# A change to a kernel

A Trainium2 kernel in Tile. Each change is traced through the code before it is run; then its result is given, and at the end why.

## The inputs

From the reference program:

~~~python
D_MODEL = 1024
BATCH = 1
SEQ = 256
DEPTH = 2
GRID_W = 64
CTX_LEN = 256
CONV_DIM = 256
CONV_GROUPS = 4
CONV_K = 3
POOL_DIM = 256
POOL_WINDOWS = (2, 4, 8, 16)
N_POOL = 4
POOL_GROUP_DIM = POOL_DIM // N_POOL
HEAD_DIM = 64
GQA_HEADS = 4
GQA_KV_HEADS = 2
GQA_DIM = GQA_HEADS * HEAD_DIM
GQA_SCALE = HEAD_DIM ** -0.5
MLA_HEADS = 4
MLA_NOPE_DIM = 64
MLA_ROPE_DIM = 32
MLA_QK_DIM = MLA_NOPE_DIM + MLA_ROPE_DIM
MLA_V_DIM = 64
MLA_Q_RANK = 256
MLA_KV_RANK = 128
MLA_DIM = MLA_HEADS * MLA_V_DIM
MLA_SCALE = MLA_QK_DIM ** -0.5
IN_LAYOUT = (("conv", 3 * CONV_DIM), ("pool", POOL_DIM), ("gqa_q", GQA_HEADS * HEAD_DIM),
             ("gqa_kv", 2 * GQA_KV_HEADS * HEAD_DIM), ("mla_q", MLA_Q_RANK), ("mla_kv", MLA_KV_RANK),
             ("mla_kr", MLA_ROPE_DIM))
D_IN = 3 * CONV_DIM + POOL_DIM + GQA_HEADS * HEAD_DIM + 2 * GQA_KV_HEADS * HEAD_DIM + MLA_Q_RANK + MLA_KV_RANK + MLA_ROPE_DIM
D_MIX = CONV_DIM + POOL_DIM + GQA_DIM + MLA_DIM
TOP_K = 2
~~~

The reference program's inputs, by name, type and shape:

~~~text
x: float32 [1, 256, 1024]
c: float32 [1, 1024]
ctx: float32 [1, 256, 1024]
c_ctx: float32 [1024]
w_mod: float32 [2, 1024, 6144]
b_mod: float32 [2, 6144]
norm1: float32 [2, 1024]
norm2: float32 [2, 1024]
w_in: float32 [2, 1024, 1952]
conv_w: float32 [2, 3, 256]
w_pool: float32 [2, 4, 64, 64]
pool_scale: float32 [2, 256]
gqa_q_norm: float32 [2, 64]
gqa_k_norm: float32 [2, 64]
mla_q_norm: float32 [2, 256]
mla_kv_norm: float32 [2, 128]
mla_w_uq: float32 [2, 256, 384]
mla_w_uk: float32 [2, 128, 256]
mla_w_uv: float32 [2, 128, 256]
mla_qk_q_norm: float32 [2, 96]
mla_qk_k_norm: float32 [2, 96]
w_out: float32 [2, 1024, 1024]
w_router: float32 [1024, 16]
b_router: float32 [16]
w_gate: float32 [2, 16, 1024, 1024]
w_up: float32 [2, 16, 1024, 1024]
w_down: float32 [2, 16, 1024, 1024]
~~~

## The kernel

This version passes the check below. Parts that the changes do not touch are left out, as marked.

~~~python
from contextlib import ExitStack
import numpy as np
import concourse.bass as bass
import concourse.tile as tile
from concourse import mybir
from concourse.bass import ds
from concourse._compat import with_exitstack
F32 = mybir.dt.float32
I32 = mybir.dt.int32
FR = mybir.dt.float32r
BF = mybir.dt.bfloat16
AF = mybir.ActivationFunctionType
ALU = mybir.AluOpType
AX = mybir.AxisListType
PSUM = bass.MemoryType.PSUM
ET = mybir.EngineType
D = 1024
EPS = 1e-6
GRID_W = 64
NE = 16
UNIT = 4096
NU = 11
BIG = 1e30
MAGIC = float(0x5F3759DF - 2 ** 31)
C_ID = 0
C_TRI = 128
C_IT = 256
C_GC, C_GS, C_MC, C_MS = 384, 448, 512, 544
C_RC = 576
C_E16 = 1088
C_E4 = 1104
C_II = 1108
C_AV = 1124
C_SW = 1132
C_PG = 1140
C_DT = 1144
C_W = 1400
def const_table():
    return np.stack([const_layer(0), const_layer(1)])
def const_layer(layer):
    c = np.zeros((128, C_W), np.float32)
    p = np.arange(128)
    c[:, C_ID:C_ID + 128] = np.eye(128, dtype=np.float32)
    c[:, C_TRI:C_TRI + 128] = (p[:, None] < p[None, :])
    c[:, C_IT:C_IT + 128] = -(p % (64 if layer else 32))[None, :]
    tok = np.arange(256)
    row = (tok // GRID_W).astype(np.float32)
    col = (tok % GRID_W).astype(np.float32)
    for rot, oc, os_ in ((64, C_GC, C_GS), (32, C_MC, C_MS)):
        n = rot // 4
        inv = np.power(np.float32(10000.0), -np.arange(n, dtype=np.float32) / np.float32(n)).astype(np.float32)
        ang = np.concatenate([row[:, None] * inv, col[:, None] * inv], axis=-1).astype(np.float32)
        for o, f in ((oc, np.cos), (os_, np.sin)):
            t = f(ang).astype(np.float32).reshape(2, 128, rot // 2)
            c[:, o:o + rot] = t.transpose(1, 0, 2).reshape(128, rot)
    t = np.arange(256)
    for ch in range(2):
        for half in range(2):
            w = (2, 4, 8, 16)[2 * ch + half]
            cnt = np.clip(t + w // 2, 0, 256) - np.clip(t - w // 2, 0, 256)
            c[64 * half:64 * half + 64, C_RC + 256 * ch:C_RC + 256 * ch + 256] = (1.0 / cnt)[None, :]
    c[:, C_E16:C_E16 + 16] = (16 - np.arange(16))[None, :]
    c[:, C_E4:C_E4 + 4] = (4 - np.arange(4))[None, :]
    c[:, C_II:C_II + 16] = (64 if layer else 32) * np.arange(16)[None, :]
    for i in range(4):
        for k in range(2):
            c[:, C_AV + 2 * i + k] = 128 * i + p + 1 if layer else 2 * (128 * i + p) + k + 1
    c[:, C_SW:C_SW + 6] = 1.0 / 64
    c[:, C_SW + 6] = 1.0 / 256
    c[:, C_SW + 7] = 1.0 / 128
    c[:, C_PG] = p // 32
    c[:, C_PG + 1] = p // 32 - 4
    if layer:
        c[:, C_DT:C_DT + 256] = 1 + np.arange(256)[None, :]
    else:
        c[:, C_DT:C_DT + 256] = 4096 + 128 * np.arange(256)[None, :] + (p - p // 32 + 4)[:, None]
    return c
ROLES = [
# ... lines 79 to 83 left out
DEPTH = 4
@with_exitstack
def dit_moe_kernel(ctx: ExitStack, tc, x, c, cctx_tok, c_ctx, w_mod, b_mod, norm1, norm2, w_in, conv_w, w_pool,
# ... lines 87 to 89 left out
    V, S, PE, G, SP = nc.vector, nc.scalar, nc.tensor, nc.gpsimd, nc.sync
    pool = ctx.enter_context(tc.tile_pool(name="main", bufs=1))
    dram = ctx.enter_context(tc.tile_pool(name="dram", bufs=1, space=bass.MemoryType.DRAM))
    psum = ctx.enter_context(tc.tile_pool(name="psum", bufs=1, space=PSUM))
    units = [pool.tile([128, UNIT], F32, name=f"u{i}", tag=f"u{i}") for i in range(NU)]
    x0 = pool.tile([128, 2, D], F32, name="x0")
    x1 = [pool.tile([128, D], F32, name=f"x{k + 2}", tag=f"x{k + 2}") for k in range(2)]
    gen = [0]
    def fresh(u, dt):
        gen[0] += 1
        units[u] = pool.tile([128, UNIT], dt, name=f"u{u}_{gen[0]}", tag=f"u{u}")
        return units[u]
    def fresh_x(k, dt):
        gen[0] += 1
        x1[k] = pool.tile([128, D], dt, name=f"x{k + 2}_{gen[0]}", tag=f"x{k + 2}")
        return x1[k]
    def X(i):
        return x0[:, i] if i < 2 else x1[i - 2]
    ident = pool.tile([128, 128], F32, name="ident")
    st = pool.tile([128, 64], F32, name="st")
    ab = pool.tile([128, 2, 2, 8], F32, name="ab")
    W = pool.tile([128, 3712], F32, name="W")
    wuq = W[:, 2688:3456].rearrange("p (k n) -> p k n", k=2)
    m_dram = dram.tile([2, 2, 6 * D], F32, name="m_dram")
    h2d = dram.tile([512 * 4, 256], F32, name="h2d")
    yd = dram.tile([4096 + 256 * 128, 256], F32, name="yd")
    hd = dram.tile([16 * 128, 256], F32, name="hd")
    def bank(tag="b", name="ps"):
        return psum.tile([128, 512], F32, name=name, tag=tag, bufs={"b": 2, "c": 2, "t": 2, "o": 1, "mod": 1}[tag])
    turn = [0]
    def bank2(name="ps"):
        turn[0] += 1
        return bank("bc"[turn[0] % 2], name=name)
    def bcast_row(src, n):
        return bass.AP(tensor=src.tensor, offset=src.offset, ap=[[0, 128], [1, n]])
    def rsqrt(y, v, hv, t):
        V.tensor_scalar(t.bitcast(I32), v.bitcast(I32), 1, None, op0=ALU.logical_shift_right)
        V.tensor_scalar(y.bitcast(I32), t.bitcast(I32), -1.0, MAGIC, op0=ALU.mult, op1=ALU.add)
        V.tensor_scalar(hv, v, 0.5, None, op0=ALU.mult)
        for _ in range(3):
            V.tensor_tensor(t, y, y, op=ALU.mult)
            V.tensor_tensor(t, t, hv, op=ALU.mult)
            V.scalar_tensor_tensor(y, t, 1.5, y, op0=ALU.subtract, op1=ALU.mult)
    def rsqrt1(y, v, hv, t):
        V.tensor_scalar(t.bitcast(I32), v.bitcast(I32), 1, None, op0=ALU.logical_shift_right)
        V.tensor_scalar(y.bitcast(I32), t.bitcast(I32), -1.0, MAGIC, op0=ALU.mult, op1=ALU.add)
        V.tensor_scalar(hv, v, 0.5, None, op0=ALU.mult)
        for _ in range(3):
            V.scalar_tensor_tensor(t, y, hv, y, op0=ALU.mult, op1=ALU.mult)
            V.scalar_tensor_tensor(y, t, 1.5, y, op0=ALU.subtract, op1=ALU.mult)
    def stats(i, n=1):
        return st[:, i:i + n]
    ctx.enter_context(tc.manual_schedule(engines={ET.SP}))
    big = []
    def big_load(dst, src):
        i = SP.dma_start(dst, src)
        if len(big) >= DEPTH:
            tc.add_manual_dep(i.ins, big[-DEPTH].ins.name,
                              mybir.DependencyInfo(mybir.DependencyClass.Sync, mybir.DependencyReason.DATA),
                              reason="bounded number of loads in flight")
        big.append(i)
    def cond(craw, sc):
        SP.dma_start(craw[:, 0], c.rearrange("o (p j) -> p (o j)", j=8))
        SP.dma_start(craw[:, 1], c_ctx.rearrange("(p j) -> p j", j=8))
        V.memset(sc, 0.0)
        for v in range(2):
            S.activation(sc[:, :, v], craw[:, v], AF.Silu)
        return sc
    def cond_at(a, b):
        return cond(W[:, a:a + 16].rearrange("p (v j) -> p v j", v=2), W[:, b:b + 256].rearrange("p (j m) -> p j m", j=8))
    sc0 = cond_at(3328, 3456)
    S.dma_start(ident, cst[0, :, C_ID:C_ID + 128])
    def mod_range(L, cc, stage, ureg, sc, after=None):
        m = ureg[:, 0:512]
        nm = None if cc == 1 else ureg[:, 512:1024]
        for v in range(2):
            S.dma_start(m[v::32, :], b_mod[L, 2048 * cc:2048 * cc + 2048].rearrange("(g n) -> g n", g=4))
            if cc == 0:
                S.dma_start(nm[64 + v::32, :], norm1[L].rearrange("(h n) -> h n", h=2))
            elif cc == 2:
                S.dma_start(nm[v:64:32, :], norm2[L].rearrange("(h n) -> h n", h=2))
        ps = bank("mod", name="psm")
        for j in range(8):
            t = stage[j % len(stage)]
            big_load(t, w_mod[L, :, 2048 * cc:2048 * cc + 2048].rearrange("(p j) n -> p j n", j=8)[:, j])
            for g in range(4):
                PE.matmul(ps[32 * g:32 * g + 32, :], sc[:, j, :], t[:, 512 * g:512 * g + 512],
                          start=(j == 0), stop=(j == 7), tile_position=(0, 32 * g))
            if after is not None:
                after(j)
        V.tensor_tensor(m, ps, m, op=ALU.add)
        if cc == 0:
            V.scalar_tensor_tensor(m[64:128], m[64:128], 1.0, nm[64:128], op0=ALU.add, op1=ALU.mult)
            pc = bank("mod", name="pc")
            pick = ident.rearrange("p (q h n) -> p h q n", q=2, h=2)[:, :, :, 0:2]
            for j in range(4):
                PE.matmul(pc[:, 8 * j:8 * j + 8], m[:, 128 * j:128 * j + 128], pick, start=True, stop=True)
            V.tensor_copy(ab.rearrange("p q v (h j) -> p (q v) h j", h=2), pc[:, 0:32].rearrange("p (j h w) -> p w h j", h=2, w=4))
        else:
            if cc == 2:
                V.scalar_tensor_tensor(m[0:64], m[0:64], 1.0, nm[0:64], op0=ALU.add, op1=ALU.mult)
            for v in range(2):
                G.dma_start(m_dram[L, v, 2048 * cc:2048 * cc + 2048].rearrange("(g n) -> g n", g=4), m[v::32, :])
    def mod_bc(dst, L, v, q):
        G.dma_start(dst, bcast_row(m_dram[L, v, 1024 * q:1024 * q + 1024], 1024))
    def layer_consts(L):
        R = ROLES[L]
        SM = units[R["SM"]]
        o = [C_W]
        def sm(n):
            a = SM[:, o[0]:o[0] + n]
            o[0] += n
            assert o[0] <= UNIT
            return a
        k = {}
        CS = k["CS"] = SM[:, 0:C_W]
# ... lines 206 to 240 left out
        CS, gg, gm, Cg, Sg, Cm, Sm = (K[n] for n in ("CS", "gg", "gm", "Cg", "Sg", "Cm", "Sm"))
# ... lines 242 to 257 left out
    def load_win(L, which, h):
        R = ROLES[L]
        wv = w_in[L].rearrange("(j p) n -> p j n", p=128)
        lo = (1024 if which == "A" else 0) + 512 * h
        n = min(512, 1952 - lo)
        t = units[R[which][h]][:, 0:8 * n].rearrange("p (j n) -> p j n", j=8)
        for q in range(2):
            big_load(t[:, 4 * q:4 * q + 4], wv[:, 4 * q:4 * q + 4, lo:lo + n])
        return t
    def attn_layer(L, K, win_a, mid, prefetch, combine):
        last = L == 1
        R = ROLES[L]
        strm = [0, 0, 1, 1]
        CS = K["CS"]
        nlat = 1 if last else 2
        NQ = 256 * nlat
# ... lines 274 to 277 left out
        XH = [W[:, 0:1024], W[:, 1024:2048]]
        order = [0, 1] if last else [1, 0]
        def split(h, l, src, eng):
            i = S.copy(h, src)
            eng.tensor_tensor(l, src, h.bitcast(F32), op=ALU.subtract)
            return i
        wring, slot = [], [0]
        def set_ring(ts):
            wring[:] = [t.rearrange("p (q n) -> p q n", q=2) for t in ts]
        if last:
            t = fresh(R["B"][0], FR)
            set_ring([t[:, 1024 * k:1024 * k + 1024] for k in range(4)])
        def follow(i, before):
            if before is not None:
                tc.add_manual_dep(i.ins, before.ins.name,
                                  mybir.DependencyInfo(mybir.DependencyClass.NoSync, mybir.DependencyReason.SCHED_ONLY),
                                  reason="the first stream goes ahead")
        def wslot(src):
            k = slot[0] % len(wring)
            slot[0] += 1
            n = int(np.prod(src.shape[1:]))
            h, l = (wring[k][:, q, 0:n] for q in range(2))
            if len(src.shape) == 3:
                h, l = (a_.rearrange("p (j n) -> p j n", j=src.shape[1]) for a_ in (h, l))
            i = split(h, l, src, V)
            if last and slot[0] <= 4:
                follow(i, combine.after)
            return h, l
        early = []
        if last:
            early = [wslot(win_a[0][:, j, 0:512]) for j in range(3)]
        scaled = None
        for s in order:
            for i in (2 * s, 2 * s + 1):
                scr = combine(i)
                follow(S.activation(scr, X(i), AF.Square, accum_out=stats(i)), scaled)
                V.tensor_scalar(stats(4 + i), stats(i), 1.0 / D, EPS, op0=ALU.mult, op1=ALU.add)
            k = 2 * s
            rsqrt(stats(8 + k, 2), stats(4 + k, 2), stats(12 + k, 2), stats(16 + k, 2))
            for i in (2 * s, 2 * s + 1):
                S.activation(XH[i % 2], X(i), AF.Copy, scale=stats(8 + i))
            ts = slice(256 * s, 256 * s + 256)
            for jh in range(4):
                pt = bank("t", name="pt")
                for jj in range(2):
                    for i in range(2):
                        PE.transpose(pt[:, 256 * jj + 128 * i:256 * jj + 128 * i + 128], XH[i][:, 128 * (2 * jh + jj):128 * (2 * jh + jj) + 128], ident)
                for jj in range(2):
                    j = 2 * jh + jj
                    o_ = units[R["CT"]][:, 256 * j:256 * j + 256] if last else raw[:, j, ts]
                    src = pt[:, 256 * jj:256 * jj + 256]
                    if not last:
                        (S.copy if jj else V.tensor_copy)(o_, src)
                    else:
                        V.tensor_scalar(o_, src, ab[:, 1, s, j:j + 1], ab[:, 0, s, j:j + 1], op0=ALU.mult, op1=ALU.add)
                        scaled = split(HTh[:, j, ts], HTl[:, j, ts], o_, G)
        if not last:
            set_ring([fresh_x(k, FR) for k in range(2)])
            early = [wslot(win_a[0][:, j, 0:512]) for j in range(2)]
            for j in range(8):
                for s in order:
                    o_ = raw[:, j, 256 * s:256 * s + 256]
                    A, B = ab[:, 1, s, j:j + 1], ab[:, 0, s, j:j + 1]
# ... lines 341 to 344 left out
                split(HTh[:, j], HTl[:, j], raw[:, j], G)
        def mm3(ps, xh, xl, yh, yl, first, end):
            PE.matmul(ps, xh, yh, start=first, stop=False)
            PE.matmul(ps, xh, yl, start=False, stop=False)
            PE.matmul(ps, xl, yh, start=False, stop=end)
        if last:
            ZL = units[R["ZA"]][:, 0:2 * 928].rearrange("p (t n) -> p t n", t=2)
            ZC = units[R["ZA"]][:, 1856:1856 + 832].rearrange("p (t n) -> p t n", t=2)
        else:
            ZL = units[R["ZA"]][:, 0:4 * 928].rearrange("p (t n) -> p t n", t=4)
        def zp(s, a, b):
            if last and s == 1:
                lo = a - 256 if a < 512 else a - 512
                return ZC[:, 0:2, lo:lo + b - a]
            return ZL[:, 2 * s:2 * s + 2, a:b]
        def za(i, a, b):
            return zp(i // 2, a, b)[:, i % 2]
        QQ, KK = units[R["QQ"]], units[R["KK"]]
        QG = QQ[:, 0:2 * NQ].rearrange("p (k t) -> p k t", k=2)
        KG = QQ[:, 2 * NQ:2 * NQ + 512]
        QM = QQ[:, 2 * NQ + 512:6 * NQ + 512].rearrange("p (h t) -> p h t", h=4)
        if last:
            KM = QQ[:, 2048:4096].rearrange("p (h t) -> p h t", h=4)
            VM = units[R["ZA"]][:, 2688:3712].rearrange("p (t n) -> p t n", t=4)
        else:
            KM = KK[:, 0:2048].rearrange("p (h t) -> p h t", h=4)
            VM = KK[:, 2048:3072].rearrange("p (t n) -> p t n", t=4)
        PPu = units[R["PP"]]
        QKM = PPu[:, 0:1536].rearrange("p (t h d) -> p t h d", t=2, d=96)
        KM2 = PPu[:, 1536:3072].rearrange("p (t h d) -> p t h d", t=2, d=96)
        QN = PPu[:, 3072:3840].rearrange("p (t h d) -> p t h d", t=2, d=64)
        MT = W[:, 0:768].rearrange("p (k t c) -> p k t c", k=3, t=2)
        SQ = W[:, 768:1536].rearrange("p (t h d) -> p t h d", t=2, d=64)
# ... lines 378 to 380 left out
        def proj(tiles, seg, tags):
            kvonly = last and tiles[0] >= 2
            lo, hi = [(256, 512), (160, 416)][seg] if kvonly else [(0, 512), (0, 416)][seg]
            pss = [bank(t_) for t_ in tags]
            for j in range(8):
                wh, wl = early.pop(0) if early else wslot(win_a[seg][:, j, lo:hi])
                for i, ps in zip(tiles, pss):
                    ti = slice(128 * i, 128 * i + 128)
                    mm3(ps[:, 0:hi - lo], HTh[:, j, ti], HTl[:, j, ti], wh, wl, j == 0, j == 7)
            for i, ps in zip(tiles, pss):
                evac(i, seg, ps[:, 96:256] if kvonly and seg else ps)
# ... lines 392 to 532 left out
        TC = 256 * nlat
        ns = nlat
        CT = units[R["CT"]][:, 0:8 * TC].rearrange("p (k t) -> p k t", k=8)
        o = [8 * TC if last else 0]
        def cv(n):
            a = units[R["CV"]][:, o[0]:o[0] + n]
            o[0] += n
            return a
# ... lines 541 to 544 left out
        def sv(a):
            return a.rearrange("p (s t) -> p s t", s=ns)
# ... lines 547 to 549 left out
        def zt(ch):
            ps = bank("b")
            for jq in range(2):
                wh, wl = wslot(win_b[ch // 4][:, 4 * jq:4 * jq + 4, 128 * (ch % 4):128 * (ch % 4) + 128])
                for jj in range(4):
                    j = 4 * jq + jj
                    mm3(ps[:, 0:TC], wh[:, jj], wl[:, jj], HTh[:, j, 0:TC], HTl[:, j, 0:TC], j == 0, j == 7)
            return ps
        def v2(ps):
            return ps[:, 0:TC].rearrange("p (s t) -> p s t", s=ns)
# ... lines 560 to 595 left out
        for s0, nk in ([(0, 4)] if last else [(2, 2), (0, 4)]):
            NK = 128 * nk
            ksl = slice(128 * s0, 128 * s0 + NK)
            cq, ncq = pst[s0 // 2][:, 8], pst[s0 // 2][:, 9]
            for hp in range(4):
                po = bank("o", name="po")
                PTs = [PTb[(2 * hp + hh) % 4] for hh in range(2)]
                for hh in range(2):
                    h = 2 * hp + hh
                    pos = 2 * (h % 2) + h // 2 if h < 4 else h
                    for qt in range(2):
# ... lines 607 to 618 left out
                        P = Pb[n % 3][:, 0:NK]
# ... lines 620 to 670 left out
        for n, i in enumerate(ts):
# ... lines 672 to 686 left out
            ss, vv, rr = stats(i), stats(4 + i), stats(8 + i)
            S.activation((x1[0][:, 512:1024] if last else W[:, 2048:2560]).bitcast(BF), X(i), AF.Square, accum_out=ss)
            V.tensor_tensor(h2, X(i), A2[v], op=ALU.mult)
            for jh in range(2):
# ... lines 691 to 696 left out
            V.tensor_scalar(vv, ss, 1.0 / D, EPS, op0=ALU.mult, op1=ALU.add)
            rsqrt1(rr, vv, stats(12 + i), stats(16 + i))
            V.scalar_tensor_tensor(lg[:, n], plog[:, 16 * i:16 * i + 16], rr, lb[:, v], op0=ALU.mult, op1=ALU.add)
            def shift(before, i=i, h2=h2, rr=rr, v=v, n=n):
                V.scalar_tensor_tensor(h2, h2, rr, B2[v], op0=ALU.mult, op1=ALU.add)
                if not last:
                    S.dma_start(h2d[512 * i:512 * i + 512].rearrange("(p g) f -> p (g f)", g=4), h2)
            choose(n, lg[:, n], shift)
            if n == 1 and not last:
                prefetch(2)
        prefetch(4)
        r = finish(lambda: prefetch(5))
        hold.__exit__(None, None, None)
        return r
    def read_counts(cnt, most):
        return nc.values_load_multi_w_load_instructions(cnt[0:1, 0:NE + 1], min_val=0, max_val=most)[1]
    def router(L, K, ts, H2):
        NT = len(ts)
        SL = 64 if L else 32
        I = 128 * NT // SL
        I0 = 4
        CS = K["CS"]
        SM = units[ROLES[L]["SM"]]
        o = [2424 if L else C_W]
        def ru(*shape):
            n = int(np.prod(shape))
            a = SM[:, o[0]:o[0] + n]
            o[0] += n
            assert o[0] <= 3843
            if len(shape) == 1:
                return a
            nm = "abcd"[:len(shape)]
            return a.rearrange("p (%s) -> p %s" % (" ".join(nm), " ".join(nm)), **dict(zip(nm, shape)))
# ... lines 730 to 736 left out
        den, ohh = ru(NT), ru(NT, 2, I)
        e4, e16 = CS[:, C_E4:C_E4 + 4], CS[:, C_E16:C_E16 + 16]
        av = CS[:, C_AV:C_AV + 2 * 4].rearrange("p (t k) -> p k t", k=2)
        gwt = st[:, 32:32 + 2 * NT].rearrange("p (k t) -> p k t", k=2)
        if L:
            ohw = ru(2, NT, 16)
            sp = x1[0][:, 0:512].rearrange("p (w k n) -> p w k n", w=2, k=2)
            M1, M2 = ([ru(2, 128), sp[:, w]] for w in range(2))
            OH = W[:, 3584:3616].rearrange("p (t e) -> p t e", e=16)
            pos1 = W[:, 3616:3648].rearrange("p (t e) -> p t e", e=16)
            keep = fresh_x(1, FR)
            iota1 = keep[:, 512:768]
            V.tensor_copy(iota1, CS[:, C_DT:C_DT + 256])
            XT = [W[:, 2048 + 512 * k:2560 + 512 * k].rearrange("p (i j t) -> p i j t", i=2, j=8) for k in range(2)]
            OHG = [keep[:, 768 + 128 * k:896 + 128 * k].rearrange("p (c s) -> p c s", c=2) for k in range(2)]
        else:
# ... lines 753 to 756 left out
            cf, key, cmax = ru(16), ru(16), ru(1)
        def select(e, pair, k):
            for c in range(2):
                V.tensor_scalar(OHG[k][:, c], iota1[:, 64 * pair:64 * pair + 64].bitcast(F32), pos1[:, c, e:e + 1],
                                OH[:, c, e:e + 1], op0=ALU.is_equal, op1=ALU.mult)
        def gather(k):
            pg = bank("mod", name="pg")
            for i in range(2):
                for c_ in range(2):
                    for g in range(4):
                        PE.matmul(pg[32 * g:32 * g + 32, 256 * i:256 * i + 256],
                                  OHG[k][:, c_, 32 * i:32 * i + 32].bitcast(F32), H2[c_][:, 256 * g:256 * g + 256],
                                  start=(c_ == 0), stop=(c_ == 1), tile_position=(0, 32 * g))
            return pg
        def spread(k, pg):
            for i in range(2):
                V.transpose(out=XT[k][:, i], in_=pg[:, 256 * i:256 * i + 256].rearrange("p (q j) -> p j q", j=8))
        MG = 1.5 * 2.0 ** 23 * SL
# ... lines 775 to 778 left out
        cnt_i = st[:, 40:57].bitcast(I32)
        def first_max(src, wts, dst, tmp, n, k, op=ALU.is_equal):
            m, m2 = ms[:, n, 2 * k:2 * k + 1], ms[:, n, 2 * k + 1:2 * k + 2]
            V.tensor_reduce(m, src, axis=AX.X, op=ALU.max)
            V.scalar_tensor_tensor(tmp, src, m, wts, op0=ALU.is_equal, op1=ALU.mult)
            V.tensor_reduce(m2, tmp, axis=AX.X, op=ALU.max)
            V.tensor_scalar(dst, tmp, m2, None, op0=op)
        def choose(n, lg, shift):
# ... lines 787 to 846 left out
            for k in range(2):
                PE.matmul(pb, M1[n][:, k], M2[n][:, k], start=(n == k == 0), stop=(n == NT - 1 and k == 1))
            if not L and n < NT - 1:
                gate_weights(n)
        def gate_weights(n):
            V.tensor_scalar(s[:, n], s[:, n], 0.5, 0.5, op0=ALU.mult, op1=ALU.add)
            V.tensor_tensor(pr2[:, :, n], oh[:, :, n], s[:, None, n].to_broadcast([128, 2, 16]), op=ALU.mult)
            V.tensor_reduce(gwt[:, :, n], pr2[:, :, n], axis=AX.X, op=ALU.add)
            V.tensor_tensor(den[:, n:n + 1], gwt[:, 0, n:n + 1], gwt[:, 1, n:n + 1], op=ALU.add)
            V.reciprocal(den[:, n:n + 1], den[:, n:n + 1])
            V.tensor_scalar(gwt[:, :, n], gwt[:, :, n], den[:, n:n + 1], None, op0=ALU.mult)
        def finish(full):
            if L:
                tvs = W[:, 3328:3456].rearrange("p (w n) -> p w n", w=2)
                V.tensor_copy(tvs, pb.rearrange("p (w n) -> p w n", w=2))
                full()
                return dict(read=lambda: read_counts(cnt_i, 256), tvs=tvs, keep=keep, XT=XT, select=select, gather=lambda k: spread(k, gather(k)))
            ig = W[:, 3328:3392].bitcast(I32)
            isx = W[:, 3392:3648].bitcast(I32)
            ti = tu[:, 2].bitcast(I32)
            def rows_in(dst, src, t):
                V.tensor_scalar(t, src, -1.0, 0.0, op0=ALU.add, op1=ALU.max)
                V.tensor_scalar(t, t, -2, None, op0=ALU.bitwise_and)
                V.tensor_scalar(dst, t, 2.0, CS[:, C_PG:C_PG + 1], op0=ALU.mult, op1=ALU.add)
            ig0 = W[:, 3664:3668].bitcast(I32)
            rows_in(ig0, pb[:, 0::16], ti[:, 0:4])
            V.tensor_copy(cnt_i[:, 16:17], cmax)
            pair = lambda a, b: a[:, None, :].to_broadcast([128, 16, 16]) if b else a.unsqueeze(2).to_broadcast([128, 16, 16])
            P, cmp = (W[:, a:a + 256].rearrange("p (q e) -> p q e", q=16) for a in (1536, 1792))
            rank, tot = W[:, 3668:3684], W[:, 3684:3700]
            eid = W[:, 3648:3664].bitcast(I32)
            V.tensor_tensor(cmp, pair(key, 1), pair(key, 0), op=ALU.is_gt)
            V.tensor_reduce(rank, cmp, axis=AX.X, op=ALU.add)
            V.tensor_scalar(rank, rank, float(SL), None, op0=ALU.mult)
            V.tensor_tensor(P, pair(CS[:, C_II:C_II + 16], 0), pair(rank, 1), op=ALU.is_equal)
            for src, dst, a, b in ((e16, eid, -1.0, 16.0), (cf, cnt_i[:, 0:16], 1.0, 0.0)):
                V.tensor_tensor(cmp, P, pair(src, 1), op=ALU.mult)
                V.tensor_reduce(tot, cmp, axis=AX.X, op=ALU.add)
                V.tensor_scalar(dst, tot, a, b, op0=ALU.mult, op1=ALU.add)
            order = nc.values_load_multi_w_load_instructions(
                eid[0:1, 0:16], engines=(ET.SP,), min_val=0, max_val=15,
                skip_runtime_bounds_check_because="a permutation of the experts")[1]
            pbs = tu[:, 1]
            for i in range(I0):
                V.tensor_tensor(cmp, P, pair(pb[:, 16 * i:16 * i + 16], 1), op=ALU.mult)
                V.tensor_reduce(pbs[:, 16 * i:16 * i + 16], cmp, axis=AX.X, op=ALU.add)
            rows_in(ig, pbs, ti)
            def rows(src, i0, i1, tv, tz):
                n = 16 * (i1 - i0)
                V.tensor_copy(tv, src)
                V.tensor_scalar(tz, tv, 0.0, None, op0=ALU.is_equal)
                V.tensor_tensor(tz, tz, CS[:, C_DT + 16 * i0:C_DT + 16 * i1], op=ALU.mult)
                V.tensor_scalar(tv, tv, 4.0, CS[:, C_PG + 1:C_PG + 2], op0=ALU.mult, op1=ALU.add)
                V.tensor_tensor(isx[:, 16 * i0:16 * i1], tv, tz, op=ALU.add)
            rows(pbs, 0, I0, tu[:, 0], tu[:, 2])
            gate_weights(NT - 1)
            pg = st[:, 24:25]
            V.tensor_copy(pg, CS[:, C_PG:C_PG + 1])
            most = nc.values_load_multi_w_load_instructions(cnt_i[0:1, NE:NE + 1], min_val=0, max_val=512)[1][0]
            with tc.If(most > 32 * I0):
                n = 16 * (I - I0)
                M2b = [W[:, a:a + 2 * n].rearrange("p (k i e) -> p k i e", k=2, e=16)
# ... lines 909 to 925 left out
    class Ring:
        def __init__(self, L):
            self.L = L
            self.uo = ROLES[L]["ring"]
            self.W = {}
            self.n = 0
            self.order = None
        def to(self, n):
            while self.n < min(2 * n, 12 * NE):
                e, k = divmod(self.n, 12)
                nm, h = ("gu"[k % 2], k // 2) if k < 8 else ("d", k - 8)
                at = ds(self.order[e], 1) if self.order and e > 1 else slice(e, e + 1)
                src = dict(g=w_gate, u=w_up, d=w_down)[nm][self.L, at].rearrange("o (p j) n -> p (o j) n", j=8)[:, 2 * h:2 * h + 2, :]
                u, q = divmod(self.n % (2 * NU), 2)
                t = units[self.uo[u]].rearrange("p (q j n) -> p q j n", q=2, j=2)
                big_load(t[:, q], src)
                for jj in range(2):
                    self.W[e, nm, 2 * h + jj] = t[:, :, jj] if nm == "g" else t[:, q, jj]
                self.n += 1
    def keep_warm(tag, n):
        ps = bank(tag, name="warm")
        for _ in range(n):
            PE.matmul(ps[:, 0:128], ident, ident, start=True, stop=True)
    def gate_up(ring, e, xTs, pss, between=None, warm=None, lag=0):
        n = len(xTs)
        for _, k, j in sorted((j + lag * k, k, j) for k in range(n) for j in range(8)):
            if j == 6 and k == 0 and warm is not None:
                warm(6)
            w = ring.W[e, "g", j]
            for g in range(4):
                PE.matmul(pss[k][32 * g:32 * g + 32, :], xTs[k][:, j, :], w[:, :, 256 * g:256 * g + 256],
                          start=(j == 0), stop=(j == 7), tile_position=(0, 32 * g))
            if j == 3 and k == n - 1 and between is not None:
                between()
    def swiglu(ps, sg, hT):
        i = S.activation(sg, ps[:, 0:256], AF.Silu)
        V.tensor_tensor(sg, sg, ps[:, 256:512], op=ALU.mult)
        V.transpose(out=hT, in_=sg.rearrange("p (q j) -> p j q", j=8))
        return i
    def moe0(r, ring, tail, tables, late):
        order, ig0, ig, isx, gwt, pg, at = (r[n] for n in ("order", "ig0", "ig", "isx", "gwt", "pg", "at"))
        counts = []
        ring.order = order
        XG = [W[:, 256 * k:256 * k + 256] for k in range(4)]
        XT = [W[:, 1024 + 256 * k:1280 + 256 * k].rearrange("p (j t) -> p j t", j=8) for k in range(2)]
        HP = W[:, 1536:2048].rearrange("p (j t) -> p j t", j=8)
        HT = [HP[:, :, 0:32], HP[:, :, 32:64]]
# ... lines 973 to 975 left out
        SG = W[:, 3072:3328]
# ... lines 977 to 981 left out
        after = []
        def gather(src, ic, b):
            G.indirect_dma_start(out=XG[b], out_offset=None, in_=src,
                                 in_offset=bass.IndirectOffsetOnAxis(ap=ic, axis=0))
        def scatter(dst, ic, src):
            return G.indirect_dma_start(out=dst, out_offset=bass.IndirectOffsetOnAxis(ap=ic, axis=0), in_=src,
                                        in_offset=None)
        def tr(dst, src):
            V.transpose(out=dst, in_=src.rearrange("p (q j) -> p j q", j=8))
        def put(y, src, dst, ic):
            S.copy(y, src)
            G.memset(spacer, 0.0)
            i = scatter(dst, ic, y)
            for o_ in scat:
                tc.declare_no_dep(i.ins, o_.ins, reason="rows of other slots")
            scat.append(i)
        def down_x(e, hT, ic, tag, y=SG):
            pd = bank(tag, name="pd")
            for j in range(8):
                w = ring.W[e, "d", j]
                for g in range(4):
                    PE.matmul(pd[32 * g:32 * g + 32, 0:256], hT[:, j, :], w[:, 256 * g:256 * g + 256],
                              start=(j == 0), stop=(j == 7), tile_position=(0, 32 * g))
            put(y, pd[:, 0:256], yd, ic)
        def gi(i, e):
            return ig[:, 16 * i + e:16 * i + e + 1]
        def si(i, e):
            return isx[:, 16 * i + e:16 * i + e + 1]
        def rest_up(e):
            def body(it):
                V.tensor_scalar(it_[:, 1:2], it_[:, 0:1], 3, 2, op0=ALU.logical_shift_right, op1=ALU.logical_shift_left)
                V.tensor_scalar(it_[:, 2:3], it_[:, 1:2], 2044.0, pg, op0=ALU.min, op1=ALU.add)
                gather(h2d, it_[:, 2:3], 3)
                tr(XT[0], XG[3])
                ps = bank("o", name="psg")
                gate_up(ring, e, [XT[0]], [ps])
                S.activation(SG, ps[:, 0:256], AF.Silu)
                V.tensor_tensor(SG, SG, ps[:, 256:512], op=ALU.mult)
                G.dma_start(hd[ds(it * 128, 128), :], SG)
            return body
        def rest_down(e):
            def body(it):
                G.dma_start(SG, hd[ds(it * 128, 128), :])
                tr(XT[0], SG)
                down_x(e, XT[0], it_[:, 0:1], "o")
            return body
        def gu(e, ts, hs, tags):
            pss = [bank2("psg") if t_ is None else bank(t_, name="psg") for t_ in tags]
            gate_up(ring, e, [XT[t] for t in ts], pss, lag=2)
            for ps, h in zip(pss, hs):
                after[:] = [swiglu(ps, SGs[h], HT[h])]
        def fetch(e):
            for i in range(3):
                gather(h2d, gi(i, e) if e else ig0[:, i:i + 1], i)
        def spread():
            for i in range(3):
                tr(XT[i], XG[i])
        def dn(e, i, tag):
            down_x(e, HT[i], si(i, e), tag, Ys[i])
        def rest(e, f):
            with tc.For_i(4, (counts[e] + 31) // 32, 1) as it:
                V.tensor_copy(it_[:, 0:1], isx[:, ds(it * 16 + e, 1)])
                f(e)(it)
        fetch(0)
        spread()
        for e in range(NE):
            with tc.manual_schedule():
# ... lines 1049 to 1057 left out
                with tc.If(v > 64, **({"label": f"more{e}"} if e else {})) as cmp:
# ... lines 1059 to 1062 left out
                    with tc.If(v > 96, label=f"most{e}"):
                        tr(XT[0], XG[3])
                        gu(e, [0], [3], ["mod"])
                        with tc.If(v > 128):
                            rest(e, rest_up)
                            rest(e, rest_down)
                        dn(e, 3, "mod")
                    dn(e, 2, "o")
                with cmp.Else():
                    dn(e, 1, "t")
                if e + 1 < NE:
                    spread()
                else:
                    tables()
            ring.to(6 * e + 6 + NU)
            if e == NE - 2:
                tail()
        u7, u4, u1, u10 = (units[u] for u in (7, 4, 1, 10))
        g2b = [u7[:, 3072:4096], u4[:, 3072:4096]]
        for k in range(2):
            SP.dma_start(g2b[k], bcast_row(m_dram[0, k, 5120:6144], 1024))
        Yt = [u.rearrange("p (k f) -> p k f", k=2) for u in (u7[:, 0:2048], u4[:, 0:2048], u1[:, 0:2048], u10[:, 2048:4096])]
        tmp = [u7[:, 2048:3072], u4[:, 2048:3072], u1[:, 2048:3072], u1[:, 3072:4096]]
        def loads(j):
            todo = {1: (0, 1, 2, 3), 3: (4,)}.get(j, ())
            for i in todo:
                if i == 4:
                    late()
                else:
                    SP.dma_start(Yt[i], yd[1024 * i:1024 * i + 1024].rearrange("(p k g) f -> p k (g f)", k=2, g=4))
        mod_range(1, 1, [units[0][:, 2048 * q:2048 * q + 2048] for q in range(2)], W[:, 2688:3200],
                  cond_at(2304, 2048), loads)
        def combine(i):
            t = tmp[i]
            S.activation(t, Yt[i][:, 0], AF.Copy, scale=gwt[:, 0, at[i]:at[i] + 1])
            V.scalar_tensor_tensor(t, Yt[i][:, 1], gwt[:, 1, at[i]:at[i] + 1], t, op0=ALU.mult, op1=ALU.add)
            V.tensor_tensor(t, t, g2b[i // 2], op=ALU.mult)
            V.tensor_tensor(X(i), X(i), t, op=ALU.add)
            return t
        combine.after = after[0]
        return combine
    def moe1(r, ring):
        tvs, keep, XT, select, gather = (r[n] for n in ("tvs", "keep", "XT", "select", "gather"))
        counts = []
        iota1 = keep[:, 512:768].bitcast(F32)
        OHT = [keep[:, 256 * k:256 * k + 256] for k in range(2)]
        yt = fresh_x(0, FR)
        Yh, Yl = yt[:, 0:512], yt[:, 512:1024]
        HT = [x0[:, 1, 512 * k:512 * k + 512].rearrange("p (j t) -> p j t", j=8) for k in range(2)]
        Yx = W[:, 2560:3072]
        SG = W[:, 3072:3328]
        g2b = x0[:, 0, 0:512]
        acc = [[bank2("acc") for h in range(2)] for c_ in range(2)]
        for c_ in range(2):
            for h in range(2):
                PE.matmul(acc[c_][h], ident, x0[:, c_, 512 * h:512 * h + 512], start=True, stop=False)
        for h in range(2):
            src = m_dram[1, 0, 5120 + 512 * h:5632 + 512 * h]
            SP.dma_start(g2b[64 * h:64 * h + 64], bass.AP(tensor=src.tensor, offset=src.offset, ap=[[0, 64], [1, 512]]))
        ring.to(NU)
        def gu(e, k, ts, between=None):
            pss = [bank("o" if k else "t", name="psg") for _ in ts]
            warm = (lambda n: keep_warm("mod", n)) if e + 1 == NE and not k and not ts[0] else None
            gate_up(ring, e, [XT[k][:, i] for i in ts], pss, between, warm)
            if warm is not None:
                warm(8)
            for ps, i in zip(pss, ts):
                swiglu(ps, SG, HT[k][:, :, 32 * i:32 * i + 32])
        def down(e, pair, k):
            c = slice(16 * pair + e, 16 * pair + e + 1)
            V.tensor_scalar(OHT[k], iota1, tvs[:, 0, c], None, op0=ALU.is_equal)
            pd = bank("o", name="pd")
            for j in range(8):
                w = ring.W[e, "d", j]
                for h in range(2):
                    PE.matmul(pd[64 * h:64 * h + 64, :], HT[k][:, j, :], w[:, 512 * h:512 * h + 512],
                              start=(j == 0), stop=(j == 7), tile_position=(0, 64 * h))
            V.scalar_tensor_tensor(Yx, pd, tvs[:, 1, c], g2b, op0=ALU.mult, op1=ALU.mult)
            if not k:
                S.copy(Yh, Yx)
                V.tensor_tensor(Yl, Yx, Yh.bitcast(F32), op=ALU.subtract)
        def combine(oht, ys, end=False):
            for y in ys:
                for c_ in range(2):
                    for h in range(2):
                        q = slice(64 * h, 64 * h + 64)
                        PE.matmul(acc[c_][h], oht[q, 128 * c_:128 * c_ + 128], y[q, :], start=False,
                                  stop=(end and y is ys[-1]))
        def more(v, pair, f, **label):
            with tc.If(v > 64 * pair, **label):
                f(pair)
                if pair < 3:
                    more(v, pair + 1, f)
        select(0, 1, 1)
        for e in range(NE):
            with tc.manual_schedule():
                def extra(pair):
                    if pair > 1:
                        select(e, pair, 1)
                    gather(1)
                    gu(e, 1, [0])
                    with tc.If(v > 64 * pair + 32):
                        gu(e, 1, [1])
                    down(e, pair, 1)
                    combine(OHT[1].bitcast(F32), [Yx])
                V.memset(HT[0][:, :, 32:64], 0.0)
                if e:
                    tc.mark_branch_hint_location(f"half{e}", counts[e] > 32, engines=[ET.PE])
                gu(e, 0, [0], (lambda: combine(OHT[0], [Yh, Yl])) if e else None)
                if not e:
                    counts.extend(r["read"]())
                v = counts[e]
                with tc.If(v > 32, **({"label": f"half{e}"} if e else {})):
                    tc.mark_branch_hint_location(f"pair{e}", v > 64, engines=[ET.PE])
                    gu(e, 0, [1])
                    more(v, 1, extra, label=f"pair{e}")
                if e + 1 < NE:
                    select(e + 1, 0, 0)
                    select(e + 1, 1, 1)
                    gather(0)
                down(e, 0, 0)
                if e + 1 == NE:
                    keep_warm("mod", 6)
                    combine(OHT[0], [Yh, Yl], True)
            ring.to(6 * e + 6 + NU)
        fu = units[ROLES[1]["ring"][0]]
        for c_ in range(2):
            for h in range(2):
                t = fu[:, 1024 * c_ + 512 * h:1024 * c_ + 512 * h + 512]
                (V.tensor_copy if h else S.copy)(t, acc[c_][h])
                S.dma_start(out[0, 128 * c_:128 * c_ + 128, 512 * h:512 * h + 512], t)
    MB = units[7][:, 3072:4096]
    def load_x(i):
        src = x[0, 128 * i:128 * i + 128, :] if i < 2 else cctx_tok[0, 128 * i - 256:128 * i - 128, :]
        SP.dma_start(X(i), src)
    def halves(*us):
        return [units[u][:, 2048 * q:2048 * q + 2048] for u in us for q in range(2)]
# ... lines 1200 to 1208 left out
    def mid0():
        st0[1] = load_win(0, "B", 1)
        mod_range(0, 1, halves(5), MB, sc0)
    def mid0b():
        st0[0] = load_win(0, "B", 0)
        mod_range(0, 2, halves(5), MB, sc0)
    def mid1():
        stage = [x0.rearrange("p a n -> p (a n)"), halves(5)[1]]
        for cc in (0, 2):
            mod_range(1, cc, stage, MB, sc0)
        return [st0[0], st0[1]]
    def load_out(L):
        R = ROLES[L]
        wo = []
        for h in range(2):
            t = units[R["O"][h]].rearrange("p (k n) -> p k n", k=8)
            big_load(t, w_out[L].rearrange("(k p) n -> p k n", p=128)[:, :, 512 * h:512 * h + 512])
            wo.append(t)
        return wo
    def mid2():
        wo = load_out(0)
        for i in (2, 3, 0, 1):
            load_x(i)
        return wo
# ... lines 1233 to 1235 left out
    def tail0():
        st1["K"] = layer_consts(1)
        st1["A"] = [load_win(1, "A", 0)]
# ... lines 1239 to 1242 left out
    def late_b():
        st1[0] = load_win(1, "B", 0)
# ... lines 1245 to 1247 left out
_INS = ['x', 'c', 'ctx', 'c_ctx', 'w_mod', 'b_mod', 'norm1', 'norm2', 'w_in', 'conv_w', 'w_pool', 'pool_scale',
        'gqa_q_norm', 'gqa_k_norm', 'mla_q_norm', 'mla_kv_norm', 'mla_w_uq', 'mla_w_uk', 'mla_w_uv',
        'mla_qk_q_norm', 'mla_qk_k_norm', 'w_out', 'w_router', 'b_router', 'w_gate', 'w_up', 'w_down']
_OUTS = [((1, 256, 1024), 'float32')]
def kernel(**inputs):
# ... lines 1253 to 1259 left out
    for name in _INS + ['cst']:
        a = const_table() if name == 'cst' else _np.ascontiguousarray(inputs[name])
        arrays[f"in_{name}_dram"] = a
        args.append(nc.dram_tensor(f"in_{name}_dram", a.shape, _mybir.dt.from_np(a.dtype), kind="ExternalInput").ap())
    for i, (shape, dtype) in enumerate(_OUTS):
        dt = _mybir.dt.from_np(_np.dtype(dtype))
        args.append(nc.dram_tensor(f"out_{i}_dram", shape, dt, kind="ExternalOutput").ap())
# ... lines 1267 to 1272 left out
~~~

## The check

Each version is built for the chip and then run in the instruction-level simulator with its race detector on. The run must end, and the outputs must be finite and agree with the reference within bounds. A version can fail by a data race, a semaphore race, a deadlock, NaN or inf, wrong values, a read of memory that it has not written, or a refusal by the build. The simulator fills memory that was never written with NaN and refuses most reads of bytes that still belong to an earlier tile. Tile gives a tile its slot at its first write; tiles of one tag take their slots in the order in which the code first writes them, while other ready work may be reordered; a deadlock over slots is found when the kernel is built. The race detector takes semaphore waits and drains, with what follows from them, as order. Queue order serves between TensorE's matmuls and transposes, except in the row-tile case below; on another engine it does not order a compute instruction's write after an earlier compute instruction's read, whatever the distance. It also counts as data races, when nothing orders them, two engines on one PSUM bank and 32-partition quadrant, reads included; two matmuls from different row tiles of one tiling mode into one bank and quadrant; and two Pool instructions in which different Q7 cores both read or both write the same 16 partitions, the cores being counted from each operand's start partition. A wait on an engine's compute instruction covers its earlier compute instructions. Most reads of SBUF or PSUM bytes last written under another tensor's name are refused, padding included.

## Change 1, to the kernel above

~~~diff
--- before.py
+++ after.py
@@ -34,7 +34,8 @@
 C_SW = 1132
 C_PG = 1140
 C_DT = 1144
-C_W = 1400
+C_RK = 1400
+C_W = 1416
 def const_table():
     return np.stack([const_layer(0), const_layer(1)])
 def const_layer(layer):
@@ -62,6 +63,8 @@
     c[:, C_E16:C_E16 + 16] = (16 - np.arange(16))[None, :]
     c[:, C_E4:C_E4 + 4] = (4 - np.arange(4))[None, :]
     c[:, C_II:C_II + 16] = (64 if layer else 32) * np.arange(16)[None, :]
+    q = np.arange(16)
+    c[:, C_RK:C_RK + 16] = np.where(q < 2, q, np.where(q % 2 == 0, 1 + q // 2, 16 - q // 2))[None, :]
     for i in range(4):
         for k in range(2):
             c[:, C_AV + 2 * i + k] = 128 * i + p + 1 if layer else 2 * (128 * i + p) + k + 1
@@ -129,7 +132,12 @@
         for _ in range(3):
             V.tensor_tensor(t, y, y, op=ALU.mult)
             V.tensor_tensor(t, t, hv, op=ALU.mult)
-            V.scalar_tensor_tensor(y, t, 1.5, y, op0=ALU.subtract, op1=ALU.mult)
+            i = V.scalar_tensor_tensor(y, t, 1.5, y, op0=ALU.subtract, op1=ALU.mult)
+        return i
+    def behind(i, before):
+        tc.add_manual_dep(i.ins, before.ins.name,
+                          mybir.DependencyInfo(mybir.DependencyClass.NoSync, mybir.DependencyReason.SCHED_ONLY),
+                          reason="the first stream goes ahead")
     def rsqrt1(y, v, hv, t):
         V.tensor_scalar(t.bitcast(I32), v.bitcast(I32), 1, None, op0=ALU.logical_shift_right)
         V.tensor_scalar(y.bitcast(I32), t.bitcast(I32), -1.0, MAGIC, op0=ALU.mult, op1=ALU.add)
@@ -307,13 +315,14 @@
         if last:
             early = [wslot(win_a[0][:, j, 0:512]) for j in range(3)]
         scaled = None
+        normed = None
         for s in order:
             for i in (2 * s, 2 * s + 1):
-                scr = combine(i)
+                scr = combine(i, normed) if last else combine(i)
                 follow(S.activation(scr, X(i), AF.Square, accum_out=stats(i)), scaled)
                 V.tensor_scalar(stats(4 + i), stats(i), 1.0 / D, EPS, op0=ALU.mult, op1=ALU.add)
             k = 2 * s
-            rsqrt(stats(8 + k, 2), stats(4 + k, 2), stats(12 + k, 2), stats(16 + k, 2))
+            normed = rsqrt(stats(8 + k, 2), stats(4 + k, 2), stats(12 + k, 2), stats(16 + k, 2))
             for i in (2 * s, 2 * s + 1):
                 S.activation(XH[i % 2], X(i), AF.Copy, scale=stats(8 + i))
             ts = slice(256 * s, 256 * s + 256)
@@ -717,7 +726,7 @@
         I0 = 4
         CS = K["CS"]
         SM = units[ROLES[L]["SM"]]
-        o = [2424 if L else C_W]
+        o = [C_W + 1024 if L else C_W]
         def ru(*shape):
             n = int(np.prod(shape))
             a = SM[:, o[0]:o[0] + n]
@@ -877,8 +886,7 @@
             eid = W[:, 3648:3664].bitcast(I32)
             V.tensor_tensor(cmp, pair(key, 1), pair(key, 0), op=ALU.is_gt)
             V.tensor_reduce(rank, cmp, axis=AX.X, op=ALU.add)
-            V.tensor_scalar(rank, rank, float(SL), None, op0=ALU.mult)
-            V.tensor_tensor(P, pair(CS[:, C_II:C_II + 16], 0), pair(rank, 1), op=ALU.is_equal)
+            V.tensor_tensor(P, pair(CS[:, C_RK:C_RK + 16], 0), pair(rank, 1), op=ALU.is_equal)
             for src, dst, a, b in ((e16, eid, -1.0, 16.0), (cf, cnt_i[:, 0:16], 1.0, 0.0)):
                 V.tensor_tensor(cmp, P, pair(src, 1), op=ALU.mult)
                 V.tensor_reduce(tot, cmp, axis=AX.X, op=ALU.add)
@@ -1092,10 +1100,12 @@
                     SP.dma_start(Yt[i], yd[1024 * i:1024 * i + 1024].rearrange("(p k g) f -> p k (g f)", k=2, g=4))
         mod_range(1, 1, [units[0][:, 2048 * q:2048 * q + 2048] for q in range(2)], W[:, 2688:3200],
                   cond_at(2304, 2048), loads)
-        def combine(i):
+        def combine(i, before=None):
             t = tmp[i]
             S.activation(t, Yt[i][:, 0], AF.Copy, scale=gwt[:, 0, at[i]:at[i] + 1])
-            V.scalar_tensor_tensor(t, Yt[i][:, 1], gwt[:, 1, at[i]:at[i] + 1], t, op0=ALU.mult, op1=ALU.add)
+            j = V.scalar_tensor_tensor(t, Yt[i][:, 1], gwt[:, 1, at[i]:at[i] + 1], t, op0=ALU.mult, op1=ALU.add)
+            if before is not None:
+                behind(j, before)
             V.tensor_tensor(t, t, g2b[i // 2], op=ALU.mult)
             V.tensor_tensor(X(i), X(i), t, op=ALU.add)
             return t
@@ -1138,7 +1148,7 @@
                     PE.matmul(pd[64 * h:64 * h + 64, :], HT[k][:, j, :], w[:, 512 * h:512 * h + 512],
                               start=(j == 0), stop=(j == 7), tile_position=(0, 64 * h))
             V.scalar_tensor_tensor(Yx, pd, tvs[:, 1, c], g2b, op0=ALU.mult, op1=ALU.mult)
-            if not k:
+            if not k and e + 1 < NE:
                 S.copy(Yh, Yx)
                 V.tensor_tensor(Yl, Yx, Yh.bitcast(F32), op=ALU.subtract)
         def combine(oht, ys, end=False):
@@ -1167,23 +1177,26 @@
                     combine(OHT[1].bitcast(F32), [Yx])
                 V.memset(HT[0][:, :, 32:64], 0.0)
                 if e:
-                    tc.mark_branch_hint_location(f"half{e}", counts[e] > 32, engines=[ET.PE])
-                gu(e, 0, [0], (lambda: combine(OHT[0], [Yh, Yl])) if e else None)
+                    tc.mark_branch_hint_location(f"half{e}", counts[e] > (64 if e + 1 == NE else 32), engines=[ET.PE])
+                gu(e, 0, [0, 1] if e + 1 == NE else [0], (lambda: combine(OHT[0], [Yh, Yl])) if e else None)
                 if not e:
                     counts.extend(r["read"]())
                 v = counts[e]
-                with tc.If(v > 32, **({"label": f"half{e}"} if e else {})):
-                    tc.mark_branch_hint_location(f"pair{e}", v > 64, engines=[ET.PE])
-                    gu(e, 0, [1])
-                    more(v, 1, extra, label=f"pair{e}")
+                if e + 1 == NE:
+                    more(v, 1, extra, label=f"half{e}")
+                else:
+                    with tc.If(v > 32, **({"label": f"half{e}"} if e else {})):
+                        tc.mark_branch_hint_location(f"pair{e}", v > 64, engines=[ET.PE])
+                        gu(e, 0, [1])
+                        more(v, 1, extra, label=f"pair{e}")
                 if e + 1 < NE:
                     select(e + 1, 0, 0)
                     select(e + 1, 1, 1)
                     gather(0)
                 down(e, 0, 0)
                 if e + 1 == NE:
-                    keep_warm("mod", 6)
-                    combine(OHT[0], [Yh, Yl], True)
+                    keep_warm("mod", 2)
+                    combine(OHT[0].bitcast(F32), [Yx], True)
             ring.to(6 * e + 6 + NU)
         fu = units[ROLES[1]["ring"][0]]
         for c_ in range(2):
~~~

### Trace

**1. The diff, hunk by hunk.**
- Constants: `C_RK = 1400`, and `C_W` goes from 1400 to 1416. The table gains 16 columns, so SM items allocated after `C_W` move by 16.
- `const_layer`: fills columns 1400..1415 with slot ranks.
- `rsqrt` returns its last VectorE instruction; a new `behind` adds a NoSync edge.
- `attn_layer`: `combine(i, normed)` for the last layer, and `normed` is kept.
- `router`: the L=1 start goes from 2424 to `C_W + 1024` = 2440; the L=0 start becomes 1416.
- `finish`: the scaling of `rank` goes, and P compares with `C_RK`.
- moe0 `combine`: takes an optional `before`.
- moe1 `down`: no Yh/Yl for expert 15.
- moe1 loop: expert 15 runs both halves unconditionally, the label "half15" moves to the `v > 64` branch, there are two warm matmuls, and the final combine is fp32 from `Yx`.

**2. Is the new table written before it is read, with the right shape?** The array has width `C_W`, and 1400 + 16 = 1416 fits exactly. `q` is a new local that no later printed line of `const_layer` reads. The DRAM tensor takes `a.shape`, and `CS = SM[:, 0:C_W]` covers the new columns. The DMA that fills CS is in the left-out part of `layer_consts`, so its width cannot be read. `CS` itself is defined by `C_W`, and the passing code needs columns up to `C_W`.

**3. Does SM still fit?** The limits are `o[0] <= UNIT` in `sm` and `o[0] <= 3843` in `ru`.
For L=1, 3843 - 2440 = 1403 floats remain. The printed requests are den 2, ohh 2*2*4 = 16, ohw 64 and M1 256, which make 338.
For L=0, 3843 - 1416 = 2427 remain. Printed are den 4, ohh 4*2*16 = 128, and cf, key and cmax 33. The rest are unseen. From use, `tu` is three rows of at least 64, because `ig` is 64 wide; the scores and one-hots are a few hundred.
`pb[:, 0::16]` goes to the four columns of `ig0`, so pb is 64 wide and the matmul operands are 128 and 64 wide. These bounded parts stay well below 2427, but the total cannot be formed. The sum in `layer_consts` cannot be formed either. Growth is 16 floats; this stays a residual risk. Live items past the router's limit of 3843 move upward, away from it.

**4. Is `C_RK` a permutation?** q=0 gives 0 and q=1 gives 1. Even q = 2, 4, ..., 14 give 2, 3, ..., 8. Odd q = 3, 5, ..., 15 give 15, 14, ..., 9. All of 0..15 appear once. `rank` counts larger keys and is now an unscaled integer, so P has a single one per row if the keys are distinct, which the old compare against 32*q also needed. `pair(.., 0)` spreads the slot value over e and `pair(rank, 1)` spreads the expert's rank over q: right orientation, matching shapes.

**5. Does anything need descending counts?** `Ring.to` uses `slice(e, e + 1)` for e ≤ 1, before the order is known. Ranks 0 and 1 remain in slots 0 and 1, as before. For e > 1 it uses `self.order[e]`, which comes from `eid`. `cnt_i`, `pbs`, `ig` and `isx` are permuted by the same P. `moe0` branches on each slot's own count in the printed lines; lines 1049 to 1062 are partly left out. Weights, counts and rows stay matched for any permutation that keeps ranks 0 and 1 in slots 0 and 1. `ig0` reads unpermuted expert 0 for slot 0, consistent with slot 0.

**6. Can the NoSync edge form a cycle or hide a needed wait?** For last, `order` is [0, 1]. On s=0, `normed` is None, so no edge. On s=1, `combine(2)` and `combine(3)` put VectorE's `j` behind the last step of s=0's `rsqrt`. That `rsqrt` needs only the combines of tiles 0 and 1, so the edge points forward. Its last step writes stats 8 and 9; `j` reads `gwt` at st columns 32..39, `Yt` and `tmp`. No shared bytes, so no data edge is replaced. Both are on VectorE. `behind` is defined in the enclosing function, and the other layer calls with one argument. No loop of waits arises here.

**7. Expert 15, `gu(15, 0, [0, 1])`: PSUM slots.** Two "t" banks are requested and two exist; experts before it release theirs after `swiglu`. "b" and "c" hold acc. The pairs run (j=0,k=0), (0,1), (1,0), and so on. At (3,1) `between` combines expert 14, whose Yh and Yl exist because 14 + 1 < 16. At (6,0) `warm(6)` takes "mod"; its last user, pg of `gather(0)`, is read by the transposes in `spread`, traced earlier. `ts[0]` is 0, so `warm` is set. The gate/up and warm streams occupy different banks and all use row position 0. Slots suffice in this written order.

**8. Are slots 32..63 finite and harmless when v ≤ 32?** `gather(0)` fills both i, and `spread` writes both `XT[0][:, i]`. Unused slots have all-zero one-hot columns, so XT is zero, silu(0)*0 is zero, and HT's upper half equals the old memset. The memset and the transpose are both on VectorE writing one tile, tracked by Tile. SG is reused in sequence by ScalarE and VectorE with Tile's waits. With v between 33 and 64 the result matches the old branch.

**9. Branch labels.** `more(v, 1, extra, label="half15")` opens `If(v > 64)`, and the hint names "half15" with `counts[e] > 64`. The hint and label "pair15" vanish together. The removed `v > 32` wrapper was implied by `v > 64`, so the extra pairs run for the same counts. `extra` reads `v` only after it is set, and `select(15, 1, 1)` was done in trip 14.

**10. Final combine.** `Yx` is written by VectorE from pd and read by TensorE as F32; Tile tracks that read. Could the dtype mix be refused? `OHT[0].bitcast(F32)` with `Yx` F32 has the form `extra` already builds with OHT[1]. Rows 0..63 go to `acc[c_][0]` and 64..127 to `acc[c_][1]`, the same row tile per bank as earlier combines, so no two row tiles of one tiling mode meet in one bank. The Trainium skill's PSUM page says a matmul without `first_mm` adds where the bit is set; the opening identity matmuls set all 512 columns. `y is ys[-1]` sets the stop on all four. An fp32 product replaces the high/low split, so precision does not fall. The evacuation copies remain dependent on it.

**11. Weighing.** Nothing printed produces a fault. The riskiest new access is the final fp32 read of `Yx`, closed by `V.scalar_tensor_tensor(Yx, ...)` immediately before it under Tile's tracking. The other is the unconditional `XT[0][:, 1]`, closed by the loop in `spread`. What could still fail is an SM assertion at build, in lines left out. The forecast is that the check is met.

Verdict before the run: it passes the check (chance of passing: 84 in 100).

### Result

The version passed the check. It also gave the right result on a Trainium2 chip.

## Why change 1 passed

A near version produced NaN or inf:

~~~text
NonfiniteError: yd_83 has 20480 nan elements, 7.8125%
~~~

From that version to this one:

~~~diff
--- before.py
+++ after.py
@@ -65,5 +65,5 @@
     c[:, C_II:C_II + 16] = (64 if layer else 32) * np.arange(16)[None, :]
     q = np.arange(16)
-    c[:, C_RK:C_RK + 16] = np.where(q < 2, q, np.where(q % 2 == 0, 1 + q // 2, 17 - q // 2))[None, :]
+    c[:, C_RK:C_RK + 16] = np.where(q < 2, q, np.where(q % 2 == 0, 1 + q // 2, 16 - q // 2))[None, :]
     for i in range(4):
         for k in range(2):
@@ -727,5 +727,5 @@
         CS = K["CS"]
         SM = units[ROLES[L]["SM"]]
-        o = [2424 if L else C_W]
+        o = [C_W + 1024 if L else C_W]
         def ru(*shape):
             n = int(np.prod(shape))
~~~

The place most easily broken is the slot-rank row: `P` is a permutation only if `C_RK` holds every value 0..15 once. `rank` counts larger keys, so it takes 0..15 for distinct keys. With `16 - q // 2` the odd slots 3, 5, ..., 15 get 15, 14, ..., 9, and the even slots 2..14 get 2..8.

The near version had `17 - q // 2`: slots 3..15 got 16, 15, ..., 10. No slot held 9, and slot 3 asked for rank 16, which no expert has. Its row of `P` is zero, so its count is 0 and its `eid` is 0 * -1 + 16 = 16, not an expert. The expert of rank 9 got no slot, and its tokens were never scattered into `yd`.

The message fits: 20480 / 256 = 80 rows, and 7.8125% means 262144 elements, or 1024 rows, the size of one `yd[1024*i:1024*i + 1024]` load. A token's choice fills four rows, so 20 choices were likely missing there. The message names `yd` but not the reading instruction. The deciding rule comes from the code, together with the check's NaN fill of unwritten memory.

The trace in hindsight. The forecast was right. Step 4 decided it: it listed all sixteen values of `C_RK` and matched them to `rank`, the property the near version breaks. Step 5 added that weights, counts and rows follow the same `P`.

Step 3 is false in one number: "M1 256, which make 338". The comprehension evaluates `ru(2, 128)` twice, once for `M1` and once for `M2`, so the printed requests are 2 + 16 + 64 + 512 = 594, still within 1403.

Steps 2, 3 and 5 rested partly on left-out lines: the load of `CS`, the remaining SM requests and the `moe0` branches. The pass settles that the build's space assertions hold.

To carry over. When a computed slot order is replaced by a constant table matched by equality, list every table value and check that each rank occurs exactly once; a missing rank leaves one expert's output rows unwritten.
